# A change to a kernel

A Trainium2 kernel in Tile. Each change is traced through the code before it is run; then its result is given, and at the end why.

## The inputs

From the reference program:

~~~python
D_MODEL = 1024
BATCH = 1
SEQ = 256
DEPTH = 1
CONV_WIDTH = 512
CONV_KERNEL = 31
N_HEADS = 8
QK_NOPE_DIM = 64
QK_ROPE_DIM = 32
V_HEAD_DIM = 64
Q_LORA_RANK = 384
KV_LORA_RANK = 256
ROPE_THETA = 10000.0
Q_BLOCK = 128
QK_HEAD_DIM = QK_NOPE_DIM + QK_ROPE_DIM
MLA_WIDTH = N_HEADS * V_HEAD_DIM
D_FF = 2816
FFN_KERNEL = 3
N_BRANCHES = 2
NORM_EPS = 1e-6
IN_SPLITS = (2 * CONV_WIDTH, Q_LORA_RANK, KV_LORA_RANK, QK_ROPE_DIM, N_BRANCHES * D_MODEL)
D_IN = 2 * CONV_WIDTH + Q_LORA_RANK + KV_LORA_RANK + QK_ROPE_DIM + N_BRANCHES * D_MODEL
DEPTH_2 = 2
CHUNK = 64
RMS_EPS = 1e-6
POOL_WINDOWS = (2, 4, 8, 16)
N_POOL_GROUPS = len(POOL_WINDOWS)
POOL_WIDTH = D_MODEL // 2
POOL_GROUP = POOL_WIDTH // N_POOL_GROUPS
CONV_CH = D_MODEL // 2
CONV_K = 3
MIX_IN0 = POOL_WIDTH + 3 * CONV_CH
HEAD_DIM = 64
N_Q_HEADS = D_MODEL // HEAD_DIM
N_KV_HEADS = 2
Q_PER_KV = N_Q_HEADS // N_KV_HEADS
WINDOW = 128
WINDOW_CHUNKS = -(-WINDOW // CHUNK)
N_BUCKETS = 32
MAX_DISTANCE = 128
def setup_inputs(seed=0):
    out = dict(first_inputs(seed))
    for name, value in second_inputs(seed + 1).items():
        if name != "x":
            out[name + "_2"] = value
    return out
def setup_inputs(seed=0):
    import zlib
    import numpy as np
    out = dict(_drawn_inputs(seed))
    spreads = {}
    factors = {'conv_ln_b': 2.702,
     'q_norm_g': 8.0,
     'kv_norm_g': 3.246,
     'ev_norm_ffn_2': 3.09,
     'od_norm_mix_2': 3.952,
     'od_sinks_2': 64.0,
     'od_b_o_2': 10.242,
     'od_norm_ffn_2': 2.67,
     'final_norm_2': 23.222,
     'od_b_qkv_2': 3.76}
    for name, (base, spread) in spreads.items():
        noise = np.random.default_rng([zlib.crc32(name.encode()), seed]).standard_normal(out[name].shape)
        drawn = base * np.exp(spread * noise) if base else spread * noise
        out[name] = __import__('jax').numpy.asarray(drawn.astype(out[name].dtype))
    for name, factor in factors.items():
        out[name] = (out[name] * factor).astype(out[name].dtype)
    return out
~~~

## The kernel

This version passes the check below. Parts that the changes do not touch are left out, as marked.

~~~python
import math
from collections import deque
from contextlib import ExitStack
import numpy as np
import concourse.bass as bass
import concourse.bacc as bacc
import concourse.tile as tile
from concourse import mybir
from concourse.bass_utils import run_bass_kernel_spmd
F32 = mybir.dt.float32
F32R = mybir.dt.float32r
I32 = mybir.dt.int32
AF = mybir.ActivationFunctionType
ALU = mybir.AluOpType
AX = mybir.AxisListType
PSUM = bass.MemoryType.PSUM
T = 256
D = 1024
KD = 8
FF = 2816
KF = 22
FE = 3584
NE = 8
H1 = 8
EPS = 1e-6
BAND = 384
TWO_PI = 6.283185307179586
C1 = 6.28125
C2 = 0.0019350051879882812
C3 = TWO_PI - C1 - C2
NCAP = 128
WARM = (25, 8, 0)
N_MORE = 6
N_BRIEF = 20
N_LATE = 20
LEAD0 = 7
LEAD1 = 14
N_HALF = 5
N_LO = 3
WHOLE = 128
AHEAD = 3
NBG = 5
PG = 8
HASTE = 300
CONV_FIRST = 14
CONV_UQ = 2
BRIEF = {"late_sq", "late_y", "late_S", "late_St", "late_xe", "late_h", "late_ht", "late_o", "hl", "bias", "xqh", "xql", "K", "Q", "gate", "V", "P", "cy", "csq"}
PLAIN = {("conv_in", 0), ("conv_in", 1)} | {("gates", i) for i in range(PG)}
N_MM = 5
N_RAW = 6
N_PAIR = 24
def _tiles(w, cols, k0=0, kn=None):
    kt = w.shape[0] // 128
    kn = kt if kn is None else kn
    v = w.reshape(kt, 128, w.shape[1])[k0:k0 + kn][:, :, cols]
    return np.ascontiguousarray(v.transpose(1, 0, 2)).reshape(128, -1)
def _span(a, n):
    return np.arange(a, a + n)
def _perm_heads():
    return np.concatenate([np.concatenate([_span(64 * i, 64), _span(64 * (8 + i), 64)]) for i in range(8)])
def _dense_chunks():
    out = []
    def full(name, tag, k, starts, n=256):
        for s in starts:
            out.append((name, tag, _span(s, n), 0, k))
    for a in (0, 512, 256, 768):
        full("w_in", "conv_in", 8, [a])
    kr = 1664
    swap = np.concatenate([_span(kr + 16, 16), _span(kr, 16)])
    rope = np.concatenate([_span(kr - 64, 64), _span(kr, 32), swap])
    qkv = np.concatenate([_span(1024, 640), rope])
    for i in range(3):
        out.append(("w_in", "lat", qkv[256 * i:256 * i + 256], 0, 8))
    for half in range(2):
        cols = []
        for h in range(4 * half, 4 * half + 4):
            b = 96 * h
            cols += [_span(b, 96), _span(b + 80, 16), _span(b + 64, 16)]
        out.append(("w_uq", "uq", np.concatenate(cols), 0, 3))
    kn = np.concatenate([_span(128 * h, 64) for h in range(8)])
    vn = kn + 64
    out.append(("w_ukv", "ukv", np.concatenate([kn, vn]), 0, 2))
    full("w_in", "gates", 8, [1696 + 256 * i for i in range(8)])
    full("w_conv_out", "conv_out", 4, [0, 512], 512)
    full("w_mla_out", "mla_out", 4, [0, 512], 512)
    full("w_out", "out1", 8, [0, 256, 512, 768])
    for i in range(11):
        full("w_ffn_up", "ffn1", 8, [256 * i, FF + 256 * i])
    def down(name, tag):
        for c in range(4):
            for k0, kn in ((0, 8), (8, 8), (16, 6)):
                out.append((name, tag, _span(256 * c, 256), k0, kn))
    down("w_ffn_down", "down1")
    full("ev_w_in_2", "ev_in", 8, [0, 256, 1024, 1536, 1280, 1792, 512, 768])
    full("ev_w_out_2", "ev_out", 8, [0, 256, 512, 768])
    for i in range(11):
        full("ev_ffn_gate_2", "ffn2", 8, [256 * i])
        full("ev_ffn_up_2", "ffn2", 8, [256 * i])
    down("ev_ffn_down_2", "down2")
    out.append(("od_w_qkv_2", "kv", _span(1024, 256), 0, 8))
    q = _perm_heads()
    for i in range(4):
        out.append(("od_w_qkv_2", "q", q[256 * i:256 * i + 256], 0, 8))
    full("od_w_o_2", "od_out", 8, [0, 256, 512, 768])
    return out
CHUNKS = _dense_chunks()
SIZES = [len(c[2]) * c[4] for c in CHUNKS]
STARTS = np.concatenate([[0], np.cumsum(SIZES)]).astype(np.int64) * 128
_VECS = [
    ("norm1_g", 8), ("conv_dw_w", 124), ("conv_dw_b", 4), ("conv_ln_g", 4), ("conv_ln_b", 4),
    ("b_conv_out", 8), ("q_norm_g", 3), ("kv_norm_g", 2), ("norm2_g", 8), ("ffn_dw_w", 132),
    ("ffn_dw_b", 44), ("norm_f_g", 8), ("ev_norm_mix_2", 8), ("ev_pool_scale_2", 4),
    ("ev_conv_w_2", 12), ("ev_norm_ffn_2", 8), ("od_norm_mix_2", 8), ("b_q", 8), ("b_kv", 2),
    ("od_b_o_2", 8), ("od_norm_ffn_2", 8), ("od_router_2", 64), ("trig", 3), ("count", 64),
]
POFF = {}
NP = 0
for _n, _c in _VECS:
    POFF[_n] = (NP, _c)
    NP += _c
def _vec(a):
    a = np.asarray(a)
    a = a.reshape(-1, a.shape[-1])
    r, c = a.shape
    return np.ascontiguousarray(a.reshape(r, c // 128, 128).transpose(2, 1, 0)).reshape(128, -1)
def _trig_columns():
    inv = (1.0 / (np.float32(10000.0) ** (np.arange(0, 32, 2, dtype=np.float32) / np.float32(32)))).astype(np.float32)
    p = np.arange(128)
    freq = inv[p % 16]
    turn = np.where(p < 96, 0.25, np.where(p < 112, 0.5, 0.0)).astype(np.float32)
    phase = (turn.astype(np.float64) * TWO_PI).astype(np.float32)
    return np.stack([freq, turn, phase], 1).astype(np.float32)
def _counts():
    t = np.arange(16, dtype=np.float32) + 1
    rows = [np.float32(1.0) / np.minimum(t, np.float32(w)) for w in (2, 4, 8, 16)]
    return np.broadcast_to(np.concatenate(rows).astype(np.float32), (128, 64))
def _buckets():
    nb, ex = 16, 8
    rel = np.arange(BAND) - 255
    n = np.abs(rel)
    nf = np.maximum(n, 1).astype(np.float32)
    large = ex + (np.log(nf / np.float32(ex)) / np.float32(math.log(128 / ex)) * np.float32(nb - ex)).astype(np.int32)
    large = np.minimum(large, nb - 1)
    b = np.where(rel > 0, nb, 0) + np.where(n < ex, n, large)
    return (np.arange(32)[:, None] == b[None, :]).astype(np.float32)
def _at(j, part):
    if part == 4:
        return 6 * j + 8 if j < 6 else 40
    return part + (6 * j - 2 if j else 0)
def _square_consts():
    i = np.eye(128, dtype=np.float32)
    u = np.triu(np.ones((128, 128), np.float32), 1)
    j = np.broadcast_to(np.arange(1, 129, dtype=np.float32), (128, 128))
    return np.concatenate([i, u, j], 1)
# ... lines 155 to 190 left out
class Stream:
    def __init__(self, k, srcs, plain):
        self.k, self.srcs, self.plain, self.wide, self.lead = k, srcs, plain, None, LEAD0
        self.loaded = self.split = self.used = 0
        self.halves = [(i, q) for i, (_, n) in enumerate(srcs) for q in range(1 if i in plain else -(-n // 1024))]
        self.raw, self.parts = {}, {}
    def load(self, upto):
        nc = self.k.nc
        while self.loaded < min(upto, len(self.srcs)):
            i = self.loaded
            ap, n = self.srcs[i]
            more = self.wide is not None and (i - self.wide) % (N_RAW + N_MORE) < N_MORE
            t = (self.k.more if more else self.k.raw).tile([128, 2048], F32, name="raw")
            nc.sync.dma_start(t[:, :n], ap)
            self.raw[i] = t
            self.loaded += 1
    def halve(self):
# ... lines 208 to 210 left out
        self.load(i + 1)
        t, n = self.raw[i], self.srcs[i][1]
        if i in self.plain:
            self.parts[i] = [(t, None, n)]
# ... lines 215 to 217 left out
        if q == 0:
            self.hi = self.k.whi.tile([128, 2048], F32R, name="whi")
            self.lo = self.k.wlo.tile([128, 2048], F32R, name="wlo")
# ... lines 221 to 227 left out
    def next(self, kn):
        i = self.used
        self.load(i + self.lead)
        while self.split < len(self.halves) and (self.halves[self.split][0] <= i or self.ahead(i) < AHEAD):
            self.halve()
        self.used += 1
        cols = self.srcs[i][1] // kn
        out = []
        for hi, lo, n in self.parts.pop(i):
            out += [(hi[:, c:c + cols], lo if lo is None else lo[:, c:c + cols]) for c in range(0, n, cols)]
        return out
    def ahead(self, i):
        return sum(len(v) for j, v in self.parts.items() if j > i)
class Act:
    def __init__(self, tiles):
        self.p = tiles
    def __getitem__(self, i):
        return self.p[i // 2][:, i % 2]
class Body:
    def __init__(self, tc, ctx, aps, dbg=None, stop=None):
        self.tc, self.nc, self.ctx, self.a, self.dbg_aps, self.stop = tc, tc.nc, ctx, aps, dbg or {}, stop
        self.bg = deque()
    def dbg(self, name, act, n=128):
        if name in self.dbg_aps:
            for i, t in enumerate(act.p):
                t = t if t.dtype == F32 else t.bitcast(F32)
                self.nc.gpsimd.dma_start(self.dbg_aps[name][:n, 2 * i:2 * i + 2], t[:n])
    def par(self, name, i=0, n=1):
        s, _ = POFF[name]
        return self.vecs[:, s + i:s + i + n]
    def pair(self, name, dt=F32, shape=(128, 2, 256)):
        return (self.bp if name in BRIEF and self.bp else self.pp).tile(list(shape), dt, name=name, tag="pair")
    def act(self, name, n, dt=F32):
        return Act([self.pair(name, dt) for _ in range(n // 2)])
    def parts(self, name, n=8):
        return self.act(name + "h", n, F32R), self.act(name + "l", n, F32R)
    def row(self, name, shape=(128, 256), dt=F32):
        return self.rp.tile(list(shape), dt, name=name, tag="row")
    def small(self, name, n):
        return self.sm.tile([128, n], F32, name=name, tag=f"s{n}")
    def bank(self, shape=(128, 2, 256), name="mm", bufs=N_MM):
        return self.ps.tile(list(shape), F32, name=name, bufs=bufs)
    def aux(self, shape=(128, 2, 256)):
        return self.bank(shape, "aux", 8 - N_MM)
    def run_bg(self, n=1):
        for _ in range(n):
            while self.bg:
                g = self.bg[0]
                if next(g, "end") == "end":
                    self.bg.popleft()
                    continue
                self.bg.rotate(-1)
                break
    def drain_bg(self):
        while self.bg:
            self.run_bg()
    def mm(self, out, a, b, start, stop):
        self.nc.tensor.matmul(out, a, b, start=start, stop=stop, skip_group_check=True)
    def warm(self, n):
        if n:
            ps = self.aux((128, 128))
            for _ in range(n):
                self.mm(ps, self.ones, self.ones, True, True)
    def next(self, kn):
        self.w = self.st.next(kn)
    def mm3(self, ps, kn, nf, x, k0=0, first=True, last=True, c0=0):
        for k, (hi, lo) in enumerate(self.w):
            xh, xl = (None, None) if lo is None else (x[0][k0 + k], x[1][k0 + k])
            for f in range(nf):
                cs = slice(c0 + 128 * f, c0 + 128 * f + 128)
                if lo is None:
                    self.mm(ps[:, f], hi[:, cs], x[2][k0 + k], first and k == 0 and f == 0, last and k == kn - 1)
                    continue
                self.mm(ps[:, f], hi[:, cs], xh, first and k == 0 and f == 0, False)
                self.mm(ps[:, f], hi[:, cs], xl, False, False)
                self.mm(ps[:, f], lo[:, cs], xh, False, last and k == kn - 1)
    def dense(self, x, kn=8, c0=0, new=True, k0=0):
        if new:
            self.next(kn)
        ps = self.bank()
        self.mm3(ps, kn, 2, x, k0, c0=c0)
        return ps
    def halve(self, h, l, src, scale=None):
        nc = self.nc
        if scale is None:
            nc.scalar.activation(h, src, AF.Copy)
            nc.vector.tensor_sub(l, src, h.bitcast(F32))
        else:
            nc.scalar.activation(h, src, AF.Identity, scale=scale)
            nc.vector.scalar_tensor_tensor(l, src, scale, h.bitcast(F32), op0=ALU.mult, op1=ALU.subtract)
    def halve_scaled(self, dst, j, src, name):
        for f in range(2):
            self.halve(dst[0][2 * j + f], dst[1][2 * j + f], src[:, f], self.par(name, 2 * j + f))
    def stat(self):
        return {"acc": self.pair("acc"), "n": 0}
    def stat_add(self, s, v):
        nc = self.nc
        if s["n"] == 0:
            nc.scalar.activation(s["acc"], v, AF.Square)
        else:
            sq = self.pair("sq")
            nc.scalar.activation(sq, v, AF.Square)
            nc.vector.tensor_add(s["acc"], s["acc"], sq)
        s["n"] += 1
    def total(self, tiles):
        ps = self.aux()
        for i, t in enumerate(tiles):
            self.mm(ps[:, 0], self.ones, t, i == 0, i == len(tiles) - 1)
        return ps[:, 0]
    def sums(self, tiles):
        ps = self.aux((128, 2, 2))
        for b in range(2):
            for i, t in enumerate(tiles):
                self.mm(ps[:, b], t[:, 128 * b:128 * b + 128], self.ones[:, :2], i == 0, i == len(tiles) - 1)
        return ps[:, :, 0]
    def inv_rms(self, ps, n=D):
        r = self.small("r", 2)
        self.nc.scalar.activation(r, ps, AF.Sqrt, scale=1.0 / n, bias=self.eps)
        self.nc.vector.reciprocal(r, r)
        return r
    def spread(self, name, r, keep=True):
        nc = self.nc
        d, ps = self.row("diag"), self.aux()[:, 0]
        for b in range(2):
            ts = slice(128 * b, 128 * b + 128)
            nc.vector.tensor_scalar(d[:, ts], self.ident, r[:, b:b + 1], None, op0=ALU.mult)
            self.mm(ps[:, ts], self.ones, d[:, ts], True, True)
        if not keep:
            return ps
        t = self.row(name)
        nc.scalar.activation(t, ps, AF.Copy)
        return t
    def stat_rms(self, s):
        return self.spread("rstd", self.inv_rms(self.sums([s["acc"][:, 0], s["acc"][:, 1]])))
    def both(self, t):
        return t[:, None, :].to_broadcast([128, 2, 256])
    def body(self):
        tc, nc, ctx, a = self.tc, self.nc, self.ctx, self.a
        self.n_raw = N_RAW
        pool = lambda n, b, **kw: ctx.enter_context(tc.tile_pool(name=n, bufs=b, **kw))
        self.cp = pool("cp", 1)
        self.raw, self.whi, self.wlo = pool("rawp", self.n_raw), pool("whip", N_LO), pool("wlop", N_LO)
        self.sm, self.rp, self.pp = pool("sm", 8), pool("rp", 8), pool("pp", N_PAIR)
        self.brief = ExitStack()
        self.wp = self.brief.enter_context(tc.tile_pool(name="wp", bufs=1))
        self.bp = self.brief.enter_context(tc.tile_pool(name="bp", bufs=N_BRIEF))
        self.ps = pool("psp", 1, space=PSUM)
        self.dram = pool("dramp", 1, space=bass.MemoryType.DRAM)
        ctx.enter_context(tc.manual_schedule(engines={mybir.EngineType.SP}))
        wd, we = a["w_dense"], a["w_exp"]
        srcs = [(bass.AP(tensor=wd.tensor, offset=wd.offset + int(s), ap=[[z, 128], [1, z]]), z)
                for s, z in zip(STARTS, SIZES)]
        srcs += [(we[e, i], 2048) for e in range(NE) for i in range(42)]
        plain = {i for i, c in enumerate(CHUNKS) if (c[1], sum(d[1] == c[1] for d in CHUNKS[:i])) in PLAIN}
        self.st = Stream(self, srcs, plain)
        self.x = self.act("x", 8)
        self.vecs = self.cp.tile([128, NP], F32, name="vecs")
        nc.scalar.dma_start(self.vecs, a["vecs"])
        for i in range(4):
            nc.sync.dma_start(self.x.p[i], a["x_t"][:, 512 * i:512 * i + 512].rearrange("p (k t) -> p k t", t=T))
        self.sq = self.cp.tile([128, 384], F32, name="squares")
        nc.gpsimd.dma_start(self.sq, a["squares"])
        self.ident, self.upper, self.iota = (self.sq[:, 128 * i:128 * i + 128] for i in range(3))
        self.ones = self.cp.tile([128, 128], F32, name="ones")
        nc.vector.memset(self.ones, 1.0)
        self.eps = self.cp.tile([128, 1], F32, name="eps")
        nc.vector.memset(self.eps, EPS)
        self.st.load(3)
        self.identr = self.cp.tile([128, 128], F32R, name="identr")
        self.warm(WARM[0])
        self.first_norm()
        for f in (self.block1, self.ffn1, self.even, self.ffn2, self.odd, self.moe):
            f()
            if self.stop == f.__name__:
                return
    def first_norm(self):
        nc = self.nc
        s = self.stat()
        xg, xf = self.act("xg", 8), self.act("xf", 8)
        for f in range(8):
            nc.scalar.activation(xg[f], self.x[f], AF.Identity, scale=self.par("norm1_g", f))
        for p in self.x.p:
            self.stat_add(s, p)
        self.xg = None, None, xg
        self.rstd = self.stat_rms(s)
        h, l = self.parts("xn")
        for i in range(4):
            nc.vector.tensor_mul(xf.p[i], xg.p[i], self.both(self.rstd))
            self.halve(h.p[i], l.p[i], xf.p[i])
        self.xn = h, l, xf
        nc.vector.tensor_copy(self.identr, self.ident)
        self.trig()
    def trig(self):
        nc = self.nc
        pi = self.row("posi", dt=I32)
        nc.gpsimd.dma_start(pi, self.a["pos"].partition_broadcast(128).rearrange("p a t -> p (a t)"))
        self.tg = self.row("trig")
        ang, n = self.tg, self.row("turns")
        nc.vector.tensor_copy(n, pi)
        nc.vector.tensor_scalar(ang, n, self.par("trig", 0), None, op0=ALU.mult)
        nc.vector.tensor_scalar(n, ang, 1.0 / TWO_PI, self.par("trig", 1), op0=ALU.mult, op1=ALU.add)
        nc.vector.tensor_scalar(n, n, 12582912.0, None, op0=ALU.add)
        nc.vector.tensor_scalar(n, n, -12582912.0, None, op0=ALU.add)
        for c in (C1, C2, C3):
            nc.vector.scalar_tensor_tensor(ang, n, -c, ang, op0=ALU.mult, op1=ALU.add)
        nc.vector.tensor_scalar(ang, ang, self.par("trig", 2), None, op0=ALU.add)
        nc.vector.tensor_scalar(ang, ang, -3.1415925, 3.1415925, op0=ALU.max, op1=ALU.min)
        nc.scalar.activation(ang, ang, AF.Sin)
    def block1(self):
        nc = self.nc
        u = self.wp.tile([128, 4, 286], F32, name="wide")
        self.wide = u
        nc.gpsimd.memset(u[:, :, :15], 0.0)
        nc.gpsimd.memset(u[:, :, 271:], 0.0)
        for i in range(2):
            x = self.xn if i else self.xg
            val, gate, z = self.dense(x), self.dense(x), self.pair("z")
            y = u[:, 2 * i:2 * i + 2, 15:271]
            if i == 0:
                nc.vector.tensor_mul(y, val, self.both(self.rstd))
                nc.vector.tensor_mul(z, gate, self.both(self.rstd))
                val, gate = y, z
            gated = nc.scalar.activation(z, gate, AF.Sigmoid)
            nc.vector.tensor_mul(y, val, z)
        with self.tc.issue_after(gated.ins):
            nc.scalar.activation(self.small("warm", 1), self.eps, AF.Sqrt)
        conv = self.conv31(u)
        step = lambda n: [next(conv) for _ in range(n)]
        lat, lp, sq = self.act("lat", 6), self.parts("lat", 6), self.act("lsq", 6)
        kr, t = self.pair("kr"), self.pair("krt")
        def latent(name, a, b):
            r = self.spread("lr", self.inv_rms(self.sums([sq[k] for k in range(a, b)]), 128 * (b - a)), False)
            for k in range(a, b):
                nc.vector.scalar_tensor_tensor(lat[k], lat[k], self.par(name + "_norm_g", k - a), r,
                                               op0=ALU.mult, op1=ALU.mult)
                self.halve(lp[0][k], lp[1][k], lat[k])
        for i in range(2):
            nc.scalar.activation(lat.p[i], self.dense(self.xn), AF.Copy)
            nc.scalar.activation(sq.p[i], lat.p[i], AF.Square)
        latent("q", 0, 3)
        p = self.dense(self.xn)
        nc.scalar.activation(lat[4], p[:, 0], AF.Copy)
        nc.scalar.activation(sq[4], lat[4], AF.Square)
        nc.vector.tensor_mul(t[64:96, 0], p[64:96, 1], self.tg[64:96])
        nc.vector.tensor_mul(t[64:96, 1], p[96:, 1], self.tg[96:])
        latent("kv", 3, 5)
        self.K, self.Q = self.act("K", 8), self.act("Q", 8)
        for r in (slice(64, 96), slice(96, 128)):
            nc.vector.tensor_add(kr[r, 1], t[64:96, 0], t[64:96, 1])
        for k in self.K.p:
            nc.scalar.activation(k[64:], kr[64:, 1:2].to_broadcast([64, 2, 256]), AF.Copy)
        gates = self.act("gate", 16)
        self.gate_i = 0
        def gate():
            p = self.dense(self.xn)
            nc.scalar.activation(gates.p[self.gate_i], p, AF.Copy)
            self.gate_i += 1
            self.run_bg(NBG)
# ... lines 486 to 499 left out
        V = []
# ... lines 501 to 517 left out
        for _ in range(8):
            gate()
        self.drain_bg()
        self.dbg("ch", self.conv[0])
# ... lines 522 to 539 left out
        self.dbg("x1", self.x)
    def project(self, y, gname, bias=None):
        s, xn = self.stat(), self.parts("xn")
        for j in range(4):
            self.residual(j, self.dense(y), s, xn, gname, bias)
        self.rstd, self.xn = self.stat_rms(s), xn
    def residual(self, j, ps, s, xn, gname, bias=None):
        nc = self.nc
        x = self.x.p[j]
        if bias is None:
            nc.vector.tensor_add(x, ps, x)
        else:
            for f in range(2):
                nc.vector.scalar_tensor_tensor(x[:, f], ps[:, f], self.par(bias, 2 * j + f), x[:, f],
                                               op0=ALU.add, op1=ALU.add)
        self.stat_add(s, x)
        if xn is not None:
            self.halve_scaled(xn, j, x, gname)
    def conv31(self, u):
        nc = self.nc
        y = self.act("cy", 4)
        n = 0
        for c in range(4):
# ... lines 563 to 572 left out
        for p in y.p:
            nc.vector.tensor_sub(p, p, self.both(mu))
        sq = self.act("csq", 4)
        for p, q in zip(y.p, sq.p):
            nc.scalar.activation(q, p, AF.Square)
# ... lines 578 to 583 left out
        for c in range(4):
            nc.scalar.activation(y[c], y[c], AF.Silu, scale=self.par("conv_ln_g", c), bias=self.par("conv_ln_b", c))
        yield
        for i in range(2):
            self.halve(self.conv[0].p[i], self.conv[1].p[i], y.p[i])
    def mla(self, V, o):
        nc = self.nc
        scale = 96.0 ** -0.5
        P, PT, R = {}, {}, {}
        po = None
        def scores(h):
# ... lines 595 to 601 left out
            for q in range(2):
                self.last_exp = nc.scalar.activation(p[:, q], ps[:, q], AF.Exp, bias=mx[:, q:q + 1], scale=scale,
                                                     accum_out=mx[:, 2 + q:3 + q])
            if h % 2 == 0:
# ... lines 606 to 608 left out
        def turn(h):
            ps = self.aux()
            for k in range(2):
                for q in range(2):
                    nc.tensor.transpose(ps[:, k, 128 * q:128 * q + 128], P[h][:, q, 128 * k:128 * k + 128], self.ident)
            t = self.pair("PT")
            nc.scalar.activation(t, ps, AF.Copy)
            PT[h] = t
# ... lines 617 to 634 left out
    def out_bank(self):
        ps = self.aux((128, 512))
        return ps[:, :256].rearrange("p (b h c) -> p b h c", b=2, h=2), ps[:, 256:]
    def turn_out(self, o, i, po, turned, r):
        nc = self.nc
        t = self.row("oq")
        nc.vector.tensor_tensor(t.rearrange("p (a c) -> p a c", c=64), po.rearrange("p b h c -> p (b h) c"),
                                r[:, :, None].to_broadcast([128, 4, 64]), op=ALU.mult)
        for b in range(2):
            nc.tensor.transpose(turned[:, 128 * b:128 * b + 128], t[:, 128 * b:128 * b + 128], self.ident)
        self.halve(o[0][i], o[1][i], turned)
    def ffn_mul(self, g, u):
        h, l = self.pair("hh", F32R), self.pair("hl", F32R)
        self.nc.vector.tensor_mul(g, g, u)
        self.halve(h, l, g)
        self.hid[0].p.append(h)
        self.hid[1].p.append(l)
    def down(self, done):
        for j in range(4):
            ps = self.bank()
            for k0, kn in ((0, 8), (8, 8), (16, 6)):
                self.next(kn)
                self.mm3(ps, kn, 2, self.hid, k0, k0 == 0, k0 == 16)
            done(j, ps)
    def ffn1(self):
# ... lines 660 to 662 left out
        for i in range(11):
            ys = []
            for part in range(2):
# ... lines 666 to 668 left out
                for f in range(2):
                    t = 22 * part + 2 * i + f
                    w = lambda j: self.par("ffn_dw_w", 3 * t + j)
                    nc.scalar.activation(y[:, f], z[:, f], AF.Identity, scale=w(1), bias=self.par("ffn_dw_b", t))
                    nc.vector.scalar_tensor_tensor(y[:, f, 1:], z[:, f, :255], w(0), y[:, f, 1:],
                                                   op0=ALU.mult, op1=ALU.add)
# ... lines 675 to 682 left out
        def done(j, ps):
            self.residual(j, ps, s, None, None)
            for f in (2 * j, 2 * j + 1):
                nc.scalar.activation(x2[f], self.x[f], AF.Identity, scale=self.par("norm_f_g", f))
            self.halve_scaled(xn, j, x2.p[j], "ev_norm_mix_2")
            self.stat_add(s2, x2.p[j])
# ... lines 689 to 701 left out
    def even(self):
# ... lines 703 to 708 left out
        ping = [self.wp.tile([128, 272], F32, name=f"ping{i}") for i in range(2)]
# ... lines 710 to 712 left out
        for i in range(2):
            p = self.dense(self.xn)
            nc.vector.tensor_mul(u[:, 2 * i:2 * i + 2, 16:272], p, rb)
        def pool():
            for g in range(4):
                ug = u[:, g, :272]
                for n in range(g + 1):
                    src, d = (ping[(n + 1) % 2] if n else ug), ping[n % 2]
                    nc.vector.tensor_add(d[:, 16:], src[:, 16:], src[:, 16 - (1 << n):272 - (1 << n)])
                yield
                t = self.row("pl")
                nc.vector.scalar_tensor_tensor(t, d[:, 16:], 0.5 ** (g + 1), ug[:, 16:],
                                               op0=ALU.mult, op1=ALU.subtract)
                nc.vector.tensor_mul(t[:, :16], d[:, 16:32], self.par("count", 16 * g, 16))
                nc.vector.tensor_sub(t[:, :16], t[:, :16], ug[:, 16:32])
                yield
                ps = self.aux()
                self.mm(ps[:, 0], pw[:, g], t, True, True)
                self.halve(y[0][g], y[1][g], ps[:, 0], self.par("ev_pool_scale_2", g))
                yield
        self.bg.append(pool())
        self.bias_table()
        cs = []
        for i in range(2):
            z, t, c = self.pair("z"), self.pair("t"), self.pair("c")
            nc.vector.tensor_mul(z, self.dense(self.xn), rb)
            self.run_bg(2)
            nc.vector.tensor_mul(t, self.dense(self.xn), rb)
            nc.vector.tensor_mul(z, z, t)
            for f in range(2):
                w = lambda j: self.par("ev_conv_w_2", 3 * (2 * i + f) + j)
                nc.scalar.activation(c[:, f], z[:, f], AF.Identity, scale=w(2))
                nc.vector.scalar_tensor_tensor(c[:, f, 1:], z[:, f, :255], w(1), c[:, f, 1:], op0=ALU.mult, op1=ALU.add)
                nc.vector.scalar_tensor_tensor(c[:, f, 2:], z[:, f, :254], w(0), c[:, f, 2:], op0=ALU.mult, op1=ALU.add)
            cs.append(c)
            self.run_bg(2)
        for i in range(2):
            t = self.pair("t")
            nc.vector.tensor_mul(t, self.dense(self.xn), rb)
            nc.vector.tensor_mul(t, t, cs[i])
            self.halve(y[0].p[2 + i], y[1].p[2 + i], t)
            self.run_bg(2)
        self.drain_bg()
        self.dbg("yh", y[0])
        self.project(y, "ev_norm_ffn_2")
        self.dbg("x3", self.x)
    def ffn2(self):
        nc = self.nc
        rb = self.both(self.rstd)
        self.hid = Act([]), Act([])
        for i in range(11):
            g, u = self.pair("y"), self.pair("z")
            nc.vector.tensor_mul(g, self.dense(self.xn), rb)
            nc.scalar.activation(g, g, AF.Silu)
            nc.vector.tensor_mul(u, self.dense(self.xn), rb)
            self.ffn_mul(g, u)
        s, xn = self.stat(), self.parts("xq")
        self.bias_load()
        self.down(lambda j, ps: self.residual(j, ps, s, xn, "od_norm_mix_2"))
        self.rstd, self.xn = self.stat_rms(s), xn
        self.dbg("x4", self.x)
    def bias_table(self):
        nc = self.nc
        oh, rb = self.pair("buckets", shape=(32, BAND)), self.row("relb", (32, 16))
        nc.gpsimd.dma_start(oh, self.a["buckets"])
        nc.gpsimd.dma_start(rb, self.a["rel_bias"])
        ps = self.aux((128, BAND))
        self.mm(ps[:16], rb, oh, True, True)
        t = self.pair("band", shape=(16, BAND))
        nc.scalar.activation(t, ps[:16], AF.Copy)
        self.skew = self.dram.tile([16, 128 * BAND], F32, name="skew")
        nc.gpsimd.dma_start(self.skew.rearrange("h (q r) -> h q r", q=128),
                            t[:, None, :].to_broadcast([16, 128, BAND]))
    def bias_load(self):
        nc = self.nc
        self.bias = Act([self.pair("bias") for _ in range(8)])
        for i, t in enumerate(self.bias.p):
            src = bass.AP(tensor=self.skew.tensor, offset=self.skew.offset + 2 * i * 128 * BAND + 127,
                          ap=[[BAND - 1, 128], [128 * BAND, 2], [1, 256]])
            nc.gpsimd.dma_start(t, src)
            nc.gpsimd.memset(t[:64, :, 192:], -1e30)
            nc.gpsimd.memset(t[64:, :, :64], -1e30)
    def odd(self):
        nc = self.nc
        rb = self.both(self.rstd)
        self.sinks = self.small("sinks", 16)
        nc.gpsimd.dma_start(self.sinks, self.a["sinks"].partition_broadcast(128).rearrange("p a t -> p (a t)"))
        gw = self.pair("gw", shape=(128, 8, 8))
        nc.vector.tensor_mul(gw, self.par("od_router_2", 0, 64).rearrange("p (k e) -> p k e", e=NE),
                             self.par("od_norm_ffn_2", 0, 8)[:, :, None].to_broadcast([128, 8, 8]))
        kv, z = self.pair("kv"), self.pair("z")
        nc.vector.tensor_mul(z, self.dense(self.xn), rb)
        for f in range(2):
            nc.scalar.activation(kv[:, f], z[:, f], AF.Identity, bias=self.par("b_kv", f))
        ps = self.aux((128, 2, 128))
        for b in range(2):
            nc.tensor.transpose(ps[:, b], kv[:, 1, 128 * b:128 * b + 128], self.ident)
        V = self.row("V2", (128, 2, 128))
        nc.scalar.activation(V, ps, AF.Copy)
        o = self.parts("o")
        stages = [self.attend(i, kv, V, o) for i in range(8)]
        self.Q = Act([])
        live = []
        def step():
            for g in live[::-1]:
                if next(g, "end") == "end":
                    live.remove(g)
        for j in range(4):
            p, z, q = self.dense(self.xn), self.pair("z"), self.pair("q")
            nc.vector.tensor_mul(z, p, rb)
            for f in range(2):
                nc.scalar.activation(q[:, f], z[:, f], AF.Identity, bias=self.par("b_q", 2 * j + f))
            self.Q.p.append(q)
            for i in (2 * j, 2 * j + 1):
                live.append(stages[i])
                step()
        while live:
            step()
        self.brief.close()
        self.bp = None
        self.brief = ExitStack()
        self.more = self.brief.enter_context(self.tc.tile_pool(name="more", bufs=N_MORE, reuse_waits="tile"))
        self.st.wide, self.st.lead = self.st.loaded, LEAD1
        s = self.stat()
        self.x0 = [[self.pair("x0", shape=(128, 512)) for _ in range(2)] for _ in range(2)]
        self.xt = [[self.pair("xt", shape=(128, 512)) for _ in range(2)] for _ in range(2)]
        self.low = self.cp.tile([128, NE, NE], F32, name="low")
        nc.vector.tensor_tensor(self.low, self.iota[:, None, :NE].to_broadcast([128, NE, NE]),
                                self.iota[:, :NE, None].to_broadcast([128, NE, NE]), op=ALU.is_lt)
        lg = self.aux((128, 2, 8))
        self.ex = {}
        for j in range(4):
            ps = self.dense(o)
            with self.tc.high_priority(offset=HASTE):
                x = self.x.p[j]
                for f in range(2):
                    nc.vector.scalar_tensor_tensor(x[:, f], ps[:, f], self.par("od_b_o_2", 2 * j + f), x[:, f],
                                                   op0=ALU.add, op1=ALU.add)
                for f in range(2):
                    for b in range(2):
                        self.mm(lg[:, b], x[:, f, 128 * b:128 * b + 128], gw[:, 2 * j + f], j + f + b == 0, j + f == 4)
                ps = self.aux()
                for f in range(2):
                    for b in range(2):
                        nc.tensor.transpose(ps[:, b, 128 * f:128 * f + 128], x[:, f, 128 * b:128 * b + 128], self.ident)
                if j == 3:
                    place = self.rank(lg)
                cs = slice(256 * (j % 2), 256 * (j % 2) + 256)
                for b in range(2):
                    nc.scalar.activation(self.x0[b][j // 2][:, cs], ps[:, b], AF.Copy)
                if j == 3:
                    place()
                    S = self.slots(0)
                    xe = self.feats(0, S)
        for x in self.x.p:
            self.stat_add(s, x)
        self.dbg("x5", self.x)
        self.weigh(s)
        self.weights(0, S, xe)
    def attend(self, i, kv, V, o):
        nc = self.nc
        s1, s0 = self.pair("s1"), self.row("s0", (128, 2, 128))
        for g in range(2):
            h, r = 8 * g + i, slice(64 * g, 64 * g + 64)
            ps = self.aux((128, BAND))
            self.mm(ps[:, :256], self.Q[i][r, 128:], kv[r, 0], True, True)
            self.mm(ps[:, 256:], self.Q[i][r, :128], kv[r, 0, :128], True, True)
            nc.vector.scalar_tensor_tensor(s1[:, g], ps[:, :256], 0.125, self.bias[h], op0=ALU.mult, op1=ALU.add)
            nc.vector.scalar_tensor_tensor(s0[:, g], ps[:, 256:], 0.125, self.bias[h][:, 128:], op0=ALU.mult, op1=ALU.add)
        m = self.small("m", 16)
        mx, nm, sm, se = (m[:, 4 * n:4 * n + 4].rearrange("p (b g) -> p b g", b=2) for n in range(4))
        sink = self.sinks[:, None, i::8].to_broadcast([128, 2, 2])
        nc.vector.tensor_reduce(mx[:, 0], s0, axis=AX.X, op=ALU.max)
        nc.vector.tensor_reduce(mx[:, 1], s1, axis=AX.X, op=ALU.max)
        nc.vector.tensor_tensor(mx, mx, sink, op=ALU.max)
        nc.vector.tensor_scalar(nm, mx, -1.0, None, op0=ALU.mult)
        nc.vector.tensor_tensor(se, sink, mx, op=ALU.subtract)
        for b, s in ((0, s0), (1, s1)):
            for g in range(2):
                nc.scalar.activation(s[:, g], s[:, g], AF.Exp, bias=nm[:, b, g:g + 1], accum_out=sm[:, b, g:g + 1])
        nc.scalar.activation(se, se, AF.Exp)
        nc.vector.tensor_add(sm, sm, se)
        nc.vector.reciprocal(sm, sm)
        yield
        pt = []
        for g in range(2):
            ps = self.aux((128, BAND))
            for n, t in enumerate((s0[:, g], s1[:, g, :128], s1[:, g, 128:])):
                nc.tensor.transpose(ps[:, 128 * n:128 * n + 128], t, self.ident)
            pt.append(self.pair("pt", shape=(128, BAND)))
            nc.scalar.activation(pt[g], ps, AF.Copy)
        yield
        po, turned = self.out_bank()
        for g in range(2):
            r = slice(64 * g, 64 * g + 64)
            self.mm(po[:, 0, g], pt[g][:, :128], V[:, 0, r], True, True)
            self.mm(po[:, 1, g], pt[g][:, 128:256], V[:, 0, r], True, False)
            self.mm(po[:, 1, g], pt[g][:, 256:], V[:, 1, r], False, True)
        self.turn_out(o, i, po, turned, m[:, 8:12])
    def rank(self, lg):
        nc = self.nc
        sm = lambda n: self.cp.tile([128, 2, NE], F32, name=n)
        l, sel, rank = self.logits, self.sel, self.ranks = sm("l"), sm("sel"), sm("rank")
        c = self.row("c", (128, 2, NE, 2 * NE))
        mine = l[:, :, :, None].to_broadcast([128, 2, NE, NE])
        other = l[:, :, None, :].to_broadcast([128, 2, NE, NE])
        nc.vector.tensor_copy(l, lg)
        nc.vector.tensor_tensor(c[:, :, :, NE:], other, mine, op=ALU.is_equal)
        nc.vector.tensor_tensor(c[:, :, :, :NE], other, mine, op=ALU.is_gt)
        nc.vector.tensor_mul(c[:, :, :, NE:], c[:, :, :, NE:], self.low[:, None].to_broadcast([128, 2, NE, NE]))
        nc.vector.tensor_reduce(rank, c, axis=AX.X, op=ALU.add)
        nc.vector.tensor_scalar(sel, rank, 2.0, None, op0=ALU.is_lt)
        self.warm(WARM[1])
        pc = self.aux((128, 3, NE))
        self.mm(pc[:, 0], self.upper, sel[:, 0], True, True)
        self.mm(pc[:, 1], self.upper, sel[:, 1], True, False)
        self.mm(pc[:, 1], self.ones, sel[:, 0], False, True)
        self.warm(WARM[2])
        self.place = sm("place")
        def place():
            nc.vector.scalar_tensor_tensor(self.place, pc[:, :2], 1.0, sel, op0=ALU.add, op1=ALU.mult)
        return place
    def weigh(self, s):
        nc = self.nc
        oh1, oh2, t = (self.cp.tile([128, 2, NE], F32, name=n) for n in ("oh1", "oh2", "ohl"))
        m = self.cp.tile([128, 5, 2], F32, name="tops")
# ... lines 939 to 947 left out
        rs = self.small("rs", 2)
        nc.scalar.activation(rs, ps[:, :, 0], AF.Sqrt, scale=1.0 / D, bias=self.eps)
        nc.vector.reciprocal(rs, rs)
        w1, w2 = m[:, 3], m[:, 4]
# ... lines 952 to 957 left out
        self.scal = self.cp.tile([128, 2, NE, 2], F32, name="scal")
# ... lines 959 to 962 left out
    def slots(self, e):
        S = self.row("S", (128, 2, NCAP))
        for b in range(2):
            self.nc.vector.tensor_scalar(S[:, b], self.iota, self.place[:, b, e:e + 1], None, op0=ALU.is_equal)
        return S
    def weights(self, e, S, xe):
        nc = self.nc
        S_t = self.row("St", (128, T), F32R)
        ps = self.aux((128, 258))
        for b in range(2):
            self.mm(ps[:, 256:], S[:, b], self.scal[:, b, e], b == 0, b == 1)
        for b in range(2):
            nc.tensor.transpose(ps[:, 128 * b:128 * b + 128], S[:, b], self.ident)
        cs = self.small("cs", 2)
        nc.vector.tensor_copy(cs, ps[:, 256:])
        nc.scalar.activation(S_t, ps[:, :256], AF.Copy)
        self.ex[e] = {"St": S_t, "cw": cs[:, 0:1], "rs": cs[:, 1:2], "x": xe}
    def feats(self, e, S):
        xe = [[self.pair("xe" + n, F32R, (128, 4, NCAP)) for _ in range(2)] for n in "hl"]
        for i in range(4):
            ps = self.aux((128, 2, NCAP))
            h, ks = i // 2, (2 * i % 4, 2 * i % 4 + 1)
            for k in ks:
                for b in range(2):
                    self.mm(ps[:, k % 2], self.x0[b][h][:, 128 * k:128 * k + 128], S[:, b], b == 0, b == 1)
            for k in ks:
                self.halve(xe[0][h][:, k], xe[1][h][:, k], ps[:, k % 2], self.par("od_norm_ffn_2", 4 * h + k))
        return xe
    def gather(self, e):
        S = self.slots(e)
        yield
        xe = self.feats(e, S)
        yield
        self.weights(e, S, xe)
    def wide_mm(self, ps, x):
        for h in range(2):
            self.next(4)
            for k, (hi, lo) in enumerate(self.w):
                xh, xl = x[0][h][:, k], x[1][h][:, k]
                self.mm(ps, xh, hi, h + k == 0, False)
                self.mm(ps, xl, hi, False, False)
                self.mm(ps, xh, lo, False, h + k == 4)
    def expert(self, e, before, after=None):
# ... lines 1006 to 1008 left out
        def hidden(g, u):
            h = self.pair("h", shape=(128, 512))
            self.last_silu = nc.scalar.activation(h, g, AF.Silu, scale=x["rs"])
            nc.vector.scalar_tensor_tensor(h, u, x["rs"], h, op0=ALU.mult, op1=ALU.mult)
            return h
        def turn(h):
            ps = self.aux((128, 4, NCAP))
            for k in range(4):
                nc.tensor.transpose(ps[:, k], h[:, 128 * k:128 * k + 128], self.ident)
            t = [self.pair("ht" + n, F32R, (128, 4, NCAP)) for n in "hl"]
            self.halve(t[0], t[1], ps)
            return t
        def down(j, t):
            for c in range(2):
                self.next(4)
                for f, (hi, lo) in enumerate(self.w):
                    hh, hl = t[0][:, f], t[1][:, f]
                    self.mm(out[c], hh, hi, j + f == 0, False)
                    self.mm(out[c], hl, hi, False, False)
                    self.mm(out[c], hh, lo, False, j == 6 and f == 3)
                if j == 6:
                    o.append([self.pair("o" + n, F32R, (128, 512)) for n in "hl"])
                    self.halve(o[c][0], o[c][1], out[c], x["cw"])
                    if after:
# ... lines 1033 to 1050 left out
    def scatter(self, S_t, o, first, cols=(0, 1)):
        for c in cols:
            for b in range(2):
                ps = self.aux((128, 512))
                st = S_t[:, 128 * b:128 * b + 128]
                self.mm(ps, st, o[c][0], True, False)
                self.mm(ps, st, o[c][1], False, True)
                self.nc.vector.tensor_add(self.xt[b][c], ps, (self.x0 if first else self.xt)[b][c])
    def count(self):
        nc = self.nc
        pc = self.aux((128, NE))
        for b in range(2):
            self.mm(pc, self.ones, self.sel[:, b], b == 0, b == 1)
        most, top = self.small("most", 1), self.cp.tile([128, 1], I32, name="topi")
        nc.vector.tensor_reduce(most, pc, axis=AX.X, op=ALU.max)
        nc.vector.tensor_copy(top, most)
        self.late = self.cp.tile([128, 2, NE], F32, name="late")
        nc.vector.tensor_scalar(self.late, self.place, -float(NCAP), None, op0=ALU.add)
        self.most = nc.values_load(top[0:1, 0:1], min_val=0, max_val=T,
                                   skip_runtime_bounds_check_because="a count of tokens")
    def overflow(self):
        self.brief.close()
        self.bp = self.ctx.enter_context(self.tc.tile_pool(name="late", bufs=N_LATE, reuse_waits="tile"))
        with self.tc.If(self.most > NCAP):
            last = None
            for e in range(NE):
                last = self.late_expert(e, last)
            end = {}, self.small("ss", 4)
            for c in range(2):
                self.square(*end, c)
            self.finish(*end)
    def late_expert(self, e, last):
        nc = self.nc
        we = self.a["w_exp"]
        def chunk(i, k):
            t = self.raw.tile([128, 2048], F32, name="raw")
            nc.sync.dma_start(t, we[e, i])
            return t.rearrange("p (k c) -> p k c", k=k)
        S, S_t = self.pair("late_S", shape=(128, 2, NCAP)), self.pair("late_St", shape=(128, T))
        with self.tc.issue_after(last.ins) if last else ExitStack():
            for b in range(2):
# ... lines 1092 to 1101 left out
        for h in range(2):
            ps = self.aux((128, 4, NCAP))
            xe.append(self.pair("late_xe", shape=(128, 4, NCAP)))
            for k in range(4):
                for b in range(2):
# ... lines 1107 to 1109 left out
        for j in range(7):
            gu = []
            for part in range(2):
# ... lines 1113 to 1117 left out
                gu.append(ps)
            t = self.pair("late_h", shape=(128, 512))
            nc.scalar.activation(t, gu[0], AF.Silu, scale=cs[:, 1:2])
            nc.vector.scalar_tensor_tensor(t, gu[1], cs[:, 1:2], t, op0=ALU.mult, op1=ALU.mult)
            ps = self.aux((128, 4, NCAP))
            for k in range(4):
                nc.tensor.transpose(ps[:, k], t[:, 128 * k:128 * k + 128], self.ident)
            ht = self.pair("late_ht", shape=(128, 4, NCAP))
            nc.scalar.activation(ht, ps, AF.Copy)
            for c in range(2):
# ... lines 1128 to 1130 left out
        for c in range(2):
            o = self.pair("late_o", shape=(128, 512))
            nc.scalar.activation(o, out[c], AF.Copy, scale=cs[:, 0:1])
            for b in range(2):
# ... lines 1135 to 1145 left out
        def after(out, c):
            self.scatter(*out, (c,))
            self.square(*end, c)
# ... lines 1149 to 1160 left out
    def square(self, y, ss, c):
        nc = self.nc
        for b in range(2):
            sq = self.pair("late_sq", shape=(128, 512))
            nc.scalar.activation(sq, self.xt[b][c], AF.Square, accum_out=ss[:, 2 * b + c:2 * b + c + 1])
            if c == 0:
                y[b] = self.pair("late_y", shape=(128, 512))
                nc.vector.tensor_mul(y[b], self.xt[b][c], self.fin[c])
    def finish(self, y, ss):
# ... lines 1170 to 1172 left out
        nc.vector.tensor_add(r, v[:, :, 0], v[:, :, 1])
        nc.scalar.activation(r, r, AF.Sqrt, scale=1.0 / D, bias=self.eps)
        nc.vector.reciprocal(r, r)
        out = lambda b, c: self.a["out"][0, 128 * b:128 * b + 128, 512 * c:512 * c + 512]
        for b in range(2):
            nc.scalar.activation(y[b], y[b], AF.Copy, scale=r[:, b:b + 1])
            nc.scalar.dma_start(out(b, 0), y[b])
            t = self.pair("late_y", shape=(128, 512))
            nc.vector.scalar_tensor_tensor(t, self.xt[b][1], r[:, b:b + 1], self.fin[1], op0=ALU.mult, op1=ALU.mult)
            nc.sync.dma_start(out(b, 1), t)
def _program(tc, aps, dbg=None, stop=None):
    with ExitStack() as ctx:
        Body(tc, ctx, aps, dbg, stop).body()
def kernel(**inputs):
    arrays = _layout(inputs)
    nc = bacc.Bacc("TRN2", target_bir_lowering=False, num_devices=1)
    aps = {n: nc.dram_tensor(n, v.shape, mybir.dt.from_np(v.dtype), kind="ExternalInput").ap()
           for n, v in arrays.items()}
    aps["out"] = nc.dram_tensor("out", (1, T, D), F32, kind="ExternalOutput").ap()
    with tile.TileContext(nc) as tc:
        _program(tc, aps)
    r = run_bass_kernel_spmd(nc, [arrays], core_ids=[0])
    return r.results[0]["out"]
~~~

## The check

Each version is built for the chip and then run in the instruction-level simulator with its race detector on. The run must end, and the outputs must be finite and agree with the reference within bounds. A version can fail by a data race, a semaphore race, a deadlock, NaN or inf, wrong values, a read of memory that it has not written, or a refusal by the build. The simulator fills memory that was never written with NaN and refuses most reads of bytes that still belong to an earlier tile. Tile gives a tile its slot at its first write; tiles of one tag take their slots in the order in which the code first writes them, while other ready work may be reordered; a deadlock over slots is found when the kernel is built. The race detector takes semaphore waits and drains, with what follows from them, as order. Queue order serves between TensorE's matmuls and transposes, except in the row-tile case below; on another engine it does not order a compute instruction's write after an earlier compute instruction's read, whatever the distance. It also counts as data races, when nothing orders them, two engines on one PSUM bank and 32-partition quadrant, reads included; two matmuls from different row tiles of one tiling mode into one bank and quadrant; and two Pool instructions in which different Q7 cores both read or both write the same 16 partitions, the cores being counted from each operand's start partition. A wait on an engine's compute instruction covers its earlier compute instructions. Most reads of SBUF or PSUM bytes last written under another tensor's name are refused, padding included.

## Change 1, to the kernel above

~~~diff
--- before.py
+++ after.py
@@ -33,10 +33,12 @@
 N_MORE = 6
 N_BRIEF = 20
 N_LATE = 20
-LEAD0 = 7
-LEAD1 = 14
+N_ROW = 6
+LEAD0 = 8
+LEAD1 = 13
 N_HALF = 5
 N_LO = 3
+N_HI = 3
 WHOLE = 128
 AHEAD = 3
 NBG = 5
@@ -44,7 +46,7 @@
 HASTE = 300
 CONV_FIRST = 14
 CONV_UQ = 2
-BRIEF = {"late_sq", "late_y", "late_S", "late_St", "late_xe", "late_h", "late_ht", "late_o", "hl", "bias", "xqh", "xql", "K", "Q", "gate", "V", "P", "cy", "csq"}
+BRIEF = {"z", "y", "late_sq", "late_y", "late_S", "late_St", "late_xe", "late_h", "late_ht", "late_o", "hl", "bias", "xqh", "xql", "K", "Q", "gate", "V", "P", "cy", "csq"}
 PLAIN = {("conv_in", 0), ("conv_in", 1)} | {("gates", i) for i in range(PG)}
 N_MM = 5
 N_RAW = 6
@@ -366,9 +368,10 @@
         self.n_raw = N_RAW
         pool = lambda n, b, **kw: ctx.enter_context(tc.tile_pool(name=n, bufs=b, **kw))
         self.cp = pool("cp", 1)
-        self.raw, self.whi, self.wlo = pool("rawp", self.n_raw), pool("whip", N_LO), pool("wlop", N_LO)
-        self.sm, self.rp, self.pp = pool("sm", 8), pool("rp", 8), pool("pp", N_PAIR)
+        self.raw, self.whi, self.wlo = pool("rawp", self.n_raw), pool("whip", N_HI), pool("wlop", N_LO)
+        self.sm, self.pp = pool("sm", 8), pool("pp", N_PAIR)
         self.brief = ExitStack()
+        self.rp = self.brief.enter_context(tc.tile_pool(name="rp", bufs=8))
         self.wp = self.brief.enter_context(tc.tile_pool(name="wp", bufs=1))
         self.bp = self.brief.enter_context(tc.tile_pool(name="bp", bufs=N_BRIEF))
         self.ps = pool("psp", 1, space=PSUM)
@@ -830,6 +833,7 @@
             step()
         self.brief.close()
         self.bp = None
+        self.rp = self.ctx.enter_context(self.tc.tile_pool(name="rows", bufs=N_ROW, reuse_waits="tile"))
         self.brief = ExitStack()
         self.more = self.brief.enter_context(self.tc.tile_pool(name="more", bufs=N_MORE, reuse_waits="tile"))
         self.st.wide, self.st.lead = self.st.loaded, LEAD1
~~~

### Trace

1. The diff, hunk by hunk.
   - Constants: adds `N_ROW = 6` and `N_HI = 3`, sets `LEAD0` 7 to 8 and `LEAD1` 14 to 13. This touches how far `Stream.load` runs ahead.
   - `BRIEF` gains "z" and "y", so those pairs move from `pp` (24 slots) to `bp` (20 slots of 2 KiB) while `bp` is set.
   - `whip` takes `N_HI` buffers. Pool `rp` (8 slots) leaves `ctx` and becomes the first pool of `brief`.
   - `odd`: after `self.brief.close()`, a new pool "rows" of 6 slots opens on `ctx` before "more".

2. Constants and `whip`. `N_HI` is 3 and `N_LO` is 3, so the count of `whi` slots is the same. No byte moves there.

3. `LEAD0 = 8` with six `raw` slots. At `next` for chunk i, `self.load(i + self.lead)` now traces the DMAs up to chunk i+7. The earlier `next(i-1)` had split until `ahead(i-1)` reached 3 halves: both halves of i and one of i+1, for 2048-column chunks. The DMA of i+7 takes the slot of i+1, whose second half is read by a line traced later. Can that wait on itself?
   - The SP queue keeps code order and up to `finish` carries only `x` and stream loads. Chunk i+1 was loaded earlier on it.
   - The second half of i+1 needs that load and a `whi`/`wlo` slot, freed by matmuls of older chunks.
   - None of these needs the DMA of i+7 or anything behind it, so the graph has no loop.

4. First, middle and last trips of that.
   - Chunk 0: loads 0..7 are traced; loads 6 and 7 wait for slots held by earlier chunks, of which 0 and 1 are plain and read directly by the matmuls of `conv_in`. Those matmuls need only the loads of 0 and 1 and `xg`.
   - Gates chunks: a plain tile i+2 holds a slot until its matmuls, which need earlier loads and `xn` only.
   - Last `q` chunk, index 107 if `od_out` is 108 to 111: `loaded` becomes 115, so every `od_out` chunk is queued before `wide = 115`.
   - After that, `lead` 13 over 6 + 6 slots reaches one past the slots, less than 14 did. The wait is again on splits that need earlier loads only.

5. `z` and `y` in `bp`: does any phase need more than 20 slots at once with a cyclic wait?
   - Block 1: two `z` tiles are first written before `K`, `Q`, `gate`, `cy` and `csq`. Each is last read by `nc.vector.tensor_mul(y, val, z)`, which needs no later brief tile. Both come free.
   - Lines 486 to 539 are partly left out, so any further `z` or `y` there cannot be checked.

6. `ffn1` and `ffn2`. Each trip writes `y` and `z` tiles and one `hl` that stays until `down`.
   - Trip 0 of `ffn2`: y, z, hl, 3 slots.
   - Trip 5: 5 held `hl` plus y, z and hl gives 8.
   - Trip 10: 10 held plus 3 gives 13. `ffn1` holds two `y` and two `z` per trip, at most about 15 (its lines are partly left out).
   - The `y`, and in `ffn2` the `z`, are released by `tensor_mul(g, g, u)` and `halve`, which wait for nothing newer than `hh` and `hl` of the same trip.

7. End of `ffn2`: 11 `hl`, then 8 `bias`, makes 19; `xqh`/`xql` add 8 more, first written in `residual`. Do the late ones block the release of `hl`?
   - `down` uses `self.bank()` four times, and mm has 5 banks. The four accumulations can end without any `residual` having run.
   - So `hl` comes free and the `xq` tiles get slots. A leftover y or z of trip 10 delays a `bias` tile only until its `halve`, which is earlier work.
   - `pp` meanwhile loses tenants: 4 x, 8 xn and 11 hh are 23 of 24, with no y or z added.

8. `even` and `odd`. In `even`, `z` is the only one of the two names printed, two tiles, released after the convolution. In `odd`, `bias` 8 and `xq` 8 make 16, and `z` adds one per projection, read by the `Identity` activations into `kv` or `q` in `pp`. If all five overlapped, the total would be 21 and the fifth would wait for the first, whose readers are earlier. No cycle. After the close `self.bp = None`, and no printed line asks for `z` or `y` from the later pool.

9. `rp` inside `brief`: which row tile is still read after the close?
   - `self.rstd` is read through `rb`, last in the `q` loop, before the close.
   - `V2`, `s0` and `oq` belong to `attend`, drained by `while live: step()`.
   - `self.tg` is read in block 1, and `relb` in `bias_table`.
   - After the close, `c`, `S` and `St` call `self.row`, and `self.rp` is already the new pool. `self.fin` and the hidden lines of `moe` and `weigh` are not shown; the `fin[c]` slices match 512-wide data, not a 256-wide row.

10. Reused bytes. "rows" lies over old row slots, and "more" now starts 6 KiB into the old region, over the last two row slots and then `wp`/`bp`. Both are opened with `reuse_waits="tile"`. The first `more` DMA can wait for `V2`, whose last reader is an `attend` matmul. Could that starve `attend`? Its inputs are `q`, `kv` and `bias`, whose loads precede chunk 115 on SP. It cannot. `c` is written under `high_priority`, but it depends on `lg`, hence on `dense(o)`, hence on every `attend`.

11. Six rows in the expert phase. `c` is 2·8·16 = 256 floats, `S` 256 and `St` 256, so each slot is 1 KiB. `c` dies in `rank`. With a scatter of e-1 deferred, the holders are St(e-1), St(e), S(e+1) and St(e+1): four. Even one more fits. The calls in `moe` and `expert` are partly left out, so this count rests on the printed `gather`, `weights` and `scatter`.

12. Space and nesting. The first phase has the same pools with the same sizes, only in another order, so its total is unchanged. Later, rows 6 + more 48 KiB is 2 KiB less than 8 + 48; with `late` it is 6 + 40. Closing order is last in, first out: `brief` closes bp, wp, rp; `rows` then sits under `more`, which `overflow` closes before `late` opens.

13. Weighing. No new operand, engine, PSUM bank or semaphore line appears, and every new reference is to a pool already open. The riskiest new access is the write of `c`, `S` and of `more` tiles over the old row slots; `reuse_waits="tile"` with `while live: step()` ahead of the close closes it. The remaining risk is a slot cycle in hidden lines of block 1 or `moe`. The forecast is a pass.

Verdict before the run: it passes the check (chance of passing: 83 in 100).

### Result

The version passed the check.

## Why change 1 passed

A near version deadlocked:

~~~text
DeadlockException: Deadlock detected!
Tile y_2869 (needed by I-2871, InstActivation from kernel.py::672) is waiting for a slot of tag 'pair' of pool 'pp' (bufs=20); all of that tag's slots are held by hh_2049, hh_2187, hh_2325, hh_2463, hh_2601, hh_2739, x_89, x_90, x_91, x_92, xnh_1634, xnh_1635, xnh_1636, xnh_1637, xnl_1638, xnl_1639, xnl_1640, xnl_1641, y_2802, z_2868.
Tile mm_3233 (needed by I-3234, InstMatmult from kernel.py::285) is waiting for a slot of tag 'mm' (without tag= or offset=, a tile's tag is its name) of pool 'psp' (bufs=5); all of that tag's slots are held by mm_2890, mm_2957, mm_3028, mm_3095, mm_3166.
[cut]
~~~

From that version to this one:

~~~diff
--- before.py
+++ after.py
@@ -31,11 +31,13 @@
 NCAP = 128
 WARM = (25, 8, 0)
-N_MORE = 7
-N_BRIEF = 24
+N_MORE = 6
+N_BRIEF = 20
 N_LATE = 20
+N_ROW = 6
 LEAD0 = 8
 LEAD1 = 13
 N_HALF = 5
 N_LO = 3
+N_HI = 3
 WHOLE = 128
 AHEAD = 3
@@ -45,9 +47,9 @@
 CONV_FIRST = 14
 CONV_UQ = 2
-BRIEF = {"late_sq", "late_y", "late_S", "late_St", "late_xe", "late_h", "late_ht", "late_o", "hl", "bias", "xqh", "xql", "K", "Q", "gate", "V", "P", "cy", "csq"}
+BRIEF = {"z", "y", "late_sq", "late_y", "late_S", "late_St", "late_xe", "late_h", "late_ht", "late_o", "hl", "bias", "xqh", "xql", "K", "Q", "gate", "V", "P", "cy", "csq"}
 PLAIN = {("conv_in", 0), ("conv_in", 1)} | {("gates", i) for i in range(PG)}
 N_MM = 5
 N_RAW = 6
-N_PAIR = 20
+N_PAIR = 24
 def _tiles(w, cols, k0=0, kn=None):
     kt = w.shape[0] // 128
@@ -367,7 +369,8 @@
         pool = lambda n, b, **kw: ctx.enter_context(tc.tile_pool(name=n, bufs=b, **kw))
         self.cp = pool("cp", 1)
-        self.raw, self.whi, self.wlo = pool("rawp", self.n_raw), pool("whip", N_LO), pool("wlop", N_LO)
-        self.sm, self.rp, self.pp = pool("sm", 8), pool("rp", 8), pool("pp", N_PAIR)
+        self.raw, self.whi, self.wlo = pool("rawp", self.n_raw), pool("whip", N_HI), pool("wlop", N_LO)
+        self.sm, self.pp = pool("sm", 8), pool("pp", N_PAIR)
         self.brief = ExitStack()
+        self.rp = self.brief.enter_context(tc.tile_pool(name="rp", bufs=8))
         self.wp = self.brief.enter_context(tc.tile_pool(name="wp", bufs=1))
         self.bp = self.brief.enter_context(tc.tile_pool(name="bp", bufs=N_BRIEF))
@@ -831,4 +834,5 @@
         self.brief.close()
         self.bp = None
+        self.rp = self.ctx.enter_context(self.tc.tile_pool(name="rows", bufs=N_ROW, reuse_waits="tile"))
         self.brief = ExitStack()
         self.more = self.brief.enter_context(self.tc.tile_pool(name="more", bufs=N_MORE, reuse_waits="tile"))
~~~

The easiest place to break is the feed-forward up phase, where tiles pile up in `pp` that only `down` can release. `x` holds 4 slots, `xnh` and `xnl` hold 8, and each of 11 trips appends one `hh`. That makes 23.

The near version had `N_PAIR = 20` and also drew `y` and `z` from `pp`. Its message lists exactly 6 `hh`, 4 `x`, 8 `xn`, `y_2802` and `z_2868`, 20 in all, with `y_2869` waiting. No `hh` can leave before `down` has read them, and `down` needs all 11. The `xn` tiles are still needed by later up projections. The wait for `mm_3233`, with five `mm` banks held, is likely the same stall: banks that cannot be emptied because the drain target has no slot.

Here `N_PAIR = 24` holds the 23. `BRIEF = {"z", "y", ...}` sends the short-lived tiles to `bp`, where at most 10 held `hl`, two `y`, two `z` and one new `hl`, 15 of `N_BRIEF = 20`, compete in `ffn1`. The deciding rule comes from the code and the message: tiles that stay live until a later phase must fit in their tag's slots together with what each trip needs.

On a chip. No chip run of this version is shown, and a pass in the simulator leaves that open.

The trace in hindsight. The forecast was right. Steps 6 and 7 decided it, with "23 of 24, with no y or z added".

False steps:
- Step 3: SP carries "only `x` and stream loads" up to `finish`. `late_expert` also issues `nc.sync.dma_start(t, we[e, i])`.
- Step 4: "index 107", "108 to 111", "`wide = 115`". The last `q` chunk is 110, `od_out` is 111 to 114, and `wide` is 110 + 8 = 118.
- Step 10: "`bias`, whose loads precede chunk 115 on SP". The bias loads are `nc.gpsimd.dma_start(t, src)`, and the chunk is 118.

Steps 5, 6, 9 and 11 rest partly on left-out lines. The pass settles their doubts about a build-time slot cycle and about stale rows for this check.

To carry over. When tiles move between pools or a tag's slot count changes, add up per tag of each pool the tiles that stay live until a later phase releases them, then add what the last trip of the loop needs at once.
